# A change to a kernel

A Trainium2 kernel in raw Bass. Each change is traced through the code before it is run; then its result is given, and at the end why.

## The inputs

From the reference program:

~~~python
D_MODEL = 1024
BATCH = 1
SEQ = 512
DEPTH = 2
GRID_W = 64
CTX_LEN = 256
HEAD_DIM = 64
GQA_Q_HEADS = 8
GQA_KV_HEADS = 2
GQA_GROUP = GQA_Q_HEADS // GQA_KV_HEADS
DIFF_HEADS = 4
DIFF_V_DIM = 2 * HEAD_DIM
CONV_CH = 512
CONV_WIDTH = 31
D_FF = -(-8 * D_MODEL // (3 * 256)) * 256
Q_BLOCK = 128
ROPE_THETA = 10000.0
EPS = 1e-6
ATTN_SCALE = HEAD_DIM ** -0.5
GQA_Q_W = GQA_Q_HEADS * HEAD_DIM
GQA_KV_W = GQA_KV_HEADS * HEAD_DIM
DIFF_QK_W = DIFF_HEADS * 2 * HEAD_DIM
DIFF_V_W = DIFF_HEADS * DIFF_V_DIM
CONV_IN_W = 2 * CONV_CH
IN_WIDTHS = (GQA_Q_W, GQA_KV_W, GQA_KV_W, DIFF_QK_W, DIFF_QK_W, DIFF_V_W, CONV_IN_W)
D_IN = sum(IN_WIDTHS)
IN_OFFSETS = tuple(int(v) for v in np.cumsum(IN_WIDTHS)[:-1])
N_BRANCH = 3
kernel_name = "hybrid_gqa_diffattn_conformer_prefix_dit"
~~~

The reference program's inputs, by name, type and shape:

~~~text
x: float32 [1, 512, 1024]
c: float32 [1, 1024]
ctx: float32 [1, 256, 1024]
c_ctx: float32 [1024]
w_mod: float32 [2, 1024, 6144]
b_mod: float32 [2, 6144]
g_norm1: float32 [2, 1024]
w_in: float32 [2, 1024, 3328]
w_gate: float32 [2, 1024, 3072]
b_gate: float32 [2, 3072]
g_q_gqa: float32 [2, 64]
g_k_gqa: float32 [2, 64]
g_q_diff: float32 [2, 64]
g_k_diff: float32 [2, 64]
lambda_q1: float32 [2, 64]
lambda_k1: float32 [2, 64]
lambda_q2: float32 [2, 64]
lambda_k2: float32 [2, 64]
g_subln: float32 [2, 128]
w_dw: float32 [2, 31, 512]
b_dw: float32 [2, 512]
g_conv_ln: float32 [2, 512]
b_conv_ln: float32 [2, 512]
w_a: float32 [2, 512, 1024]
w_b: float32 [2, 512, 1024]
w_c: float32 [2, 512, 1024]
w_out: float32 [2, 1024, 1024]
g_norm2: float32 [2, 1024]
w_ffn_in: float32 [2, 1024, 5632]
w_ffn_out: float32 [2, 2816, 1024]
~~~

## The kernel

This version passes the check below. Parts that the changes do not touch are left out, as marked.

~~~python
from contextlib import ExitStack, contextmanager
import math
import numpy as np
import concourse.bass as bass
from concourse import mybir
F32 = mybir.dt.float32
F32R = mybir.dt.float32r
ALU = mybir.AluOpType
ACT = mybir.ActivationFunctionType
AX_X = mybir.AxisListType.X
P = 128
D = 1024
KC = D // P
DEPTH = 2
LAT, CTX = 512, 256
TOK = LAT + CTX
# ... lines 17 to 25 left out
D_FF = 2816
FC = D_FF // P
IN_TILES = 26
GROUPS = [(0, 8), (8, 8), (16, 6)]
# ... lines 30 to 35 stand in the diff
V_G = V_BMOD + DEPTH * 6 * KC * 2
V_BGATE = V_G + DEPTH * 2 * KC * 2
V_GQK = V_BGATE + DEPTH * 24
V_GSUB = V_GQK + DEPTH * 4
V_BDW = V_GSUB + DEPTH
V_GLN = V_BDW + DEPTH * CC
V_BLN = V_GLN + DEPTH * CC
V_LAM = V_BLN + DEPTH * CC
VECS = V_LAM + DEPTH * 4 * HEAD
K_COS, K_SIN, K_ONES, K_BLOCK, K_ID = 0, LAT, 2 * LAT, 2 * LAT + P, 2 * LAT + 2 * P
CONSTS = 2 * LAT + 3 * P
class Counts:
    def __init__(self):
        self.n, self.loops = {}, []
    def at(self, name, off=0):
        v = self.n.get(name, 0) + off
        for i, per in self.loops:
            if per.get(name):
                v = i * per[name] + v
        return v
# ... lines 56 to 63 left out
    def step(self, name, k=1):
        self.n[name] = self.n.get(name, 0) + k
    @contextmanager
    def repeat(self, eng, n, per):
        before = dict(self.n)
        with eng.Fori(0, n) as i:
            self.loops.append((i, per))
            yield i
            self.loops.pop()
        for name in set(self.n) | set(per):
            moved = self.n.get(name, 0) - before.get(name, 0)
            assert moved in (0, per.get(name, 0)), (name, moved, per.get(name, 0))
            self.n[name] = before.get(name, 0) + n * per.get(name, 0)
# ... lines 77 to 80 left out
def build(nc, xT, vecs, consts, wdw, w_mod, w_in, w_gate, w_br, w_out, w_fi, w_fo, out):
    x_next = nc.dram_tensor("x_next", (P, KC, LAT), F32).ap()
    with ExitStack() as ctx:
        def sb(name, shape, dt):
            return ctx.enter_context(nc.sbuf_tensor(name, shape, dt))
        sems = {}
        def S(name):
# ... lines 88 to 95 stand in the diff
        X = sb("X", [P, KC, TOK], F32)
        M = sb("M", [P, KC * TOK + 768], F32)
        U = sb("U", [P, CC * UW], F32)
        G = sb("G", [P, TOK], F32)
        T = sb("T", [P, TOK], F32)
        R = sb("R", [P, TOK], F32)
        V = sb("V", [P, VECS], F32)
        K = sb("K", [P, CONSTS], F32)
        WDW = sb("WDW", [P, DEPTH, CC, 4 * TAPS4], F32)
        MOD = sb("MOD", [P, DEPTH, 6, KC, 2], F32)
        A = sb("A", [P, DEPTH, 2, KC, 2], F32)
        SCX = sb("SCX", [P, KC, P], F32R)
        NEGLAM = sb("NEGLAM", [P, DEPTH], F32)
# ... lines 109 to 116 left out
        QK = RB[:, 0:4 * TOK].rearrange("p (w s t) -> p w s t", w=2, s=2)
        VT = RB[:, 4 * TOK:6 * TOK].rearrange("p (s k d) -> p s k d", s=2, k=6)
# ... lines 119 to 121 left out
        MM = M[:, 0:KC * TOK].rearrange("p (k t) -> p k t", k=KC)
# ... lines 123 to 131 left out
        ps = lambda n, w: ctx.enter_context(nc.psum_tensor(n, [P, w], F32))
        acc = [ps("acc0", 512), ps("acc1", 512)]
        aux = [ps("aux0", 512), ps("aux1", 512)]
        sco = [ps("sco0", 1024), ps("sco1", 1024)]
        def n_tok(l):
            return TOK if l == 0 else LAT
# ... lines 138 to 147 left out
        nr = lambda l: len(ranges(l, False))
# ... lines 149 to 154 left out
        def per_diff(l):
            return dict(tile=4, acc=2 * nr(l) + 4 + 2 * nb(l), aux=2 + 2 + 2 + aux_att(l),
# ... lines 157 to 159 left out
        def mod_here(l, b=None, g=None):
            return l == 0 and (b is not None or g < 2)
        def with_mod(per, here):
            return dict(per, tile=per["tile"] + 2, mod=1) if here else per
        def per_merge(l, b):
            return with_mod(dict(tile=2, acc=2 * nr(l)), mod_here(l, b=b))
        def per_out(l):
            return dict(tile=2, acc=2 * nr(l))
# ... lines 168 to 173 stand in the diff
                eng.wait_ge(S(f"{kind}_free{b}"), n + 2)
        def conv_width(l):
            return UW - TAPS if l == 0 else LAT
# ... lines 177 to 182 left out
        X1 = X[:, :, :].rearrange("p k t -> p (k t)")
# ... lines 184 to 189 left out
        def _(sp):
            c = Counts()
            def tile(src, n):
                s, _ = c.pair("tile")
                dst = STG[:, s, 0:n]
                sp.wait_ge(S("w_split"), 2 * c.at("tile") + 2)
                sp.dma_start(dst, src).then_inc(S(f"w_load{s}"), 16)
# ... lines 197 to 207 stand in the diff
                with c.repeat(sp, 4, per_gqa(l)) as j:
                    for s in range(2):
                        tile(w_in[l, j * 2 + (2 + s)], KC * P)
                with c.repeat(sp, 4, per_diff(l)) as h:
                    for s in range(4):
                        tile(w_in[l, h * 4 + (10 + s)], KC * P)
                for b in range(3):
                    with c.repeat(sp, KC, per_merge(l, b)) as j:
                        if mod_here(l, b=b):
                            tile(w_mod[j + (MOD_FIRST + b * KC), 0], KC * P)
                        tile(w_gate[l, j + b * KC], KC * P)
                        if mod_here(l, b=b):
                            tile(w_mod[j + (MOD_FIRST + b * KC), 1], KC * P)
                        tile(w_br[l, j + b * KC], CC * P)
                    if b == 2:
                        sp.wait_ge(S("c_split"), CC * (l + 1))
                        if l == 0:
                            sp.dma_start(X[:, :, :], xT).then_inc(S("x"), 16)
                        else:
                            sp.dma_start(X[:, :, 0:LAT], x_next).then_inc(S("x"), 16)
                with c.repeat(sp, 4, per_out(l)) as j:
                    for s in range(2):
                        tile(w_out[l, j * 2 + s], KC * P)
                for g, (k0, n) in enumerate(GROUPS):
                    with c.repeat(sp, n, per_ffn(l, g)) as f:
                        for s in range(2):
                            if mod_here(l, g=g):
                                tile(w_mod[f + (MOD_GROUPS + (g + 1) * KC), s], KC * P)
                            tile(w_fi[l, f * 2 + (2 * k0 + s)], KC * P)
                    with c.repeat(sp, 4, per_out(l)) as j:
                        for s in range(2):
                            tile(w_fo[l, j * 2 + s][:, k0 * P:(k0 + n) * P], n * P)
                sp.wait_ge(S("x_done"), l + 1)
                if l == 0:
                    sp.dma_start(x_next, X[:, :, 0:LAT]).then_inc(S("saved"), 16)
                    sp.wait_ge(S("saved"), 16)
                    sp.sem_inc(S("x_saved"), 1)
                else:
                    sp.dma_start(out, X[:, :, 0:LAT]).then_inc(S("stored"), 16)
                    sp.wait_ge(S("stored"), 16)
        @block.gpsimd
        def _(pool):
            c = Counts()
            def split(n):
                s, _ = c.pair("tile")
                for h, (a, w) in enumerate(halves(n)):
                    pool.wait_ge(S("w_hi"), 2 * c.at("tile") + h + 1)
                    nc.gpsimd.tensor_tensor(WLO[:, s, a:a + w], STG[:, s, a:a + w], WHI[:, s, a:a + w].bitcast(F32),
                                            ALU.subtract).then_inc(S("w_split"), 1)
                c.step("tile")
            pool.sem_inc(S("w_split"), 4)
            nc.gpsimd.memset(U[:, :], 0.0).then_inc(S("u_zero"), 1)
            nc.gpsimd.memset(EC[:, 0:1], EPS).then_inc(S("ec"), 1)
            nc.gpsimd.memset(EC[:, 1:2], HEAD * EPS).then_inc(S("ec"), 1)
            nc.gpsimd.memset(EC[:, 2:3], 0.0).then_inc(S("ec"), 1)
# ... lines 263 to 271 stand in the diff
                with c.repeat(pool, 4, per_gqa(l)):
                    for s in range(2):
                        split(KC * P)
                with c.repeat(pool, 4, per_diff(l)):
                    for s in range(4):
                        split(KC * P)
                for b in range(3):
                    with c.repeat(pool, KC, per_merge(l, b)):
                        for m in ([KC, KC, KC, CC] if mod_here(l, b=b) else [KC, CC]):
                            split(m * P)
                with c.repeat(pool, 4, per_out(l)):
                    for s in range(2):
                        split(KC * P)
# ... lines 285 to 295 left out
        def _(pe):
# ... lines 297 to 301 left out
            def close_acc(mm):
                mm.then_inc(S("acc_full"), 1)
# ... lines 304 to 308 left out
            def close_aux(mm):
                mm.then_inc(S("aux_full"), 1)
                c.step("aux")
            def product(dst, lh, ll, rh, rl, first, last):
                nc.tensor.matmul(dst, lh, rh, start=first, stop=False)
                nc.tensor.matmul(dst, lh, rl, start=False, stop=False)
# ... lines 315 to 321 stand in the diff
                    for k in range(kn):
                        if n == 0 and k in (0, kn // 2):
# ... lines 324 to 335 stand in the diff
                s, _ = c.pair("tile")
                for k in range(4):
                    if k % 2 == 0:
                        wait_half(k // 2)
                    for w in (WHI, WLO):
                        mm = nc.tensor.matmul(sco[0][:, 0:MOD_GROUP], SCX[:, 4 * q + k, :],
                                              w[:, s, k * MOD_GROUP:(k + 1) * MOD_GROUP],
                                              start=(q == k == 0 and w is WHI), stop=(q == 1 and k == 3 and w is WLO))
                mm.then_inc(S("mod_full"), 1)
                c.step("tile")
                c.step("mod", q)
            def turn_mod():
                pe.wait_ge(S("mod_row"), c.at("mod") + 1)
                pe.wait_ge(S("mod_sum"), c.at("mod"))
                pe.sem_inc(S("pe_turn"), 1)
                for k in range(2):
                    t = nc.tensor.transpose(sco[1][:, 4 * k:4 * k + 4], MROW[:, k * P:(k + 1) * P], IDENT[0:4, 0:4])
                t.then_inc(S("mod_turned"), 1)
            def head_sums(p, n, *backs):
                wait_read(pe, c, "acc", *backs)
                for a, w in halves(n):
                    close_aux(nc.tensor.matmul(open_aux()[:, 0:w], BLOCK, XS[:, p, a:a + w], start=True, stop=True))
            def turn_v(p, *backs):
                wait_read(pe, c, "acc", *backs)
                for a in range(2):
                    dst = open_aux()
                    for k in range(3):
                        t = nc.tensor.transpose(dst[:, k * P:(k + 1) * P], XG[:, p, (3 * a + k) * P:(3 * a + k + 1) * P], IDENT)
                    close_aux(t)
            def score(side, q, k0):
# ... lines 366 to 368 left out
                for a, w, o in ([(0, LAT, 0), (LAT, CTX, LAT)] if k0 == 0 else [(LAT, CTX, 0)]):
                    mm = product(sco[s][:, o:o + w], QK[h, 0, 0, q:q + P], QK[h, 0, 1, q:q + P],
                                 QK[h, 1, 0, a:a + w], QK[h, 1, 1, a:a + w], True, True)
                mm.then_inc(S("scored"), 1)
# ... lines 373 to 382 left out
            def weigh(blk, k0, since):
                wait_read(pe, c, "aux", since + 1, since + 2)
                dst = open_acc()
                for k in range(k0, 6):
                    mm = product(dst[:, 0:256], VT[:, 0, k, :], VT[:, 1, k, :],
                                 PT[:, blk % 2, 0, k, :], PT[:, blk % 2, 1, k, :], k == k0, k == 5)
                close_acc(mm)
            def sub_sums(blk):
                wait_read(pe, c, "acc", 1)
                close_acc(nc.tensor.matmul(open_acc()[:, 0:256], ONES, OSQ[:, blk % 3, :], start=True, stop=True))
            def norm_sums(n, src):
# ... lines 394 to 418 stand in the diff
                        c.step("qk", 1)
# ... lines 420 to 432 stand in the diff
                            wait_read(pe, c, "aux", 1, 2)
                        items = attention_items(l, maps)
                        ahead = 2 if maps == 1 else 1
# ... lines 436 to 455 left out
                for b in range(3):
                    for j in range(1):
                        with c.repeat(pe, KC, per_merge(l, b)):
                            if mod_here(l, b=b):
                                mod_half(0)
                            tile(KC, H, slim)
                            if mod_here(l, b=b):
# ... lines 463 to 469 stand in the diff
                            c.step("lsum")
                            pe.wait_ge(S("lsum"), c.at("lsum"))
                            for a, w in conv_halves(l):
                                close_acc(nc.tensor.matmul(open_acc()[:, 0:w], ONES, U[:, a:a + w], start=True, stop=True))
                with c.repeat(pe, 4, per_out(l)):
                    for s in range(2):
                        tile(KC, H, slim, ready=("msplit", KC * l))
                norm(l, 1, n)
                for g, (k0, m) in enumerate(GROUPS):
                    with c.repeat(pe, m, per_ffn(l, g)):
                        for s in range(2):
# ... lines 481 to 487 stand in the diff
        @block.scalar
        def _(act):
            c = Counts()
# ... lines 491 to 500 left out
            def settle():
                act.sem_inc(S("act_turn"), 1)
            def hi(n=KC * P, acc=0, modt=0):
                s, k = c.pair("tile")
                act.wait_ge(S(f"w_load{s}"), k * 16 + 16)
                act.wait_ge(S("acc_full"), c.at("acc") + (acc + 1))
                act.wait_ge(S("mod_full"), c.at("modt") + (modt + 1))
                for a, w in halves(n):
                    nc.scalar.activation(WHI[:, s, a:a + w], STG[:, s, a:a + w], ACT.Copy).then_inc(S("w_hi"), 1)
                c.step("tile")
            def fn(dst, src, f, sem=None, **kw):
                ins = nc.scalar.activation(dst, src, f, **kw)
                if sem:
                    ins.then_inc(S(sem), 1)
                return ins
            def exp_set():
                nc.scalar.preload_act_table_set("natural_log_exp_and_others")
            def evac_norm(l, p, rngs, g):
                for a, w in rngs:
                    b = wait_acc()
                    fn(XG[:, p, a:a + w], acc[b][:, 0:w], ACT.Identity, scale=V[:, V_GQK + 4 * l + g:V_GQK + 4 * l + g + 1], bias=EC[:, 2:3], sem="xgw")
                    fn(XS[:, p, a:a + w], acc[b][:, 0:w], ACT.Square, sem=f"acc_free{b}")
            def finish_norm(p, n, is_q):
# ... lines 524 to 528 left out
                fn(R[:, 0:n], R[:, 0:n], ACT.Exp, scale=-0.5, sem="rs")
# ... lines 530 to 532 left out
                fn(QK[:, 0 if is_q else 1, 0, 0:n], XG[:, p, 0:n], ACT.Copy, sem="qhi")
                c.step("qk")
            def evac_v(p, rngs):
                for a, w in rngs:
                    b = wait_acc()
                    fn(XG[:, p, a:a + w], acc[b][:, 0:w], ACT.Copy, sem=f"acc_free{b}")
            def finish_v():
                for a in range(2):
                    b = wait_aux()
                    fn(VT[:, 0, 3 * a:3 * a + 3, :], v4(aux[b], 0, 3, P), ACT.Copy, sem="vhi")
# ... lines 543 to 551 left out
            def evac_conv_g(p, rngs):
                for a, w in rngs:
                    b = wait_acc()
                    fn(XS[:, p, a:a + w], acc[b][:, 0:w], ACT.Sigmoid, sem=f"acc_free{b}")
            def exp(k, k0):
                s, _ = c.pair("sc")
                slot = k % 4
                n = TOK if k0 == 0 else CTX
                act.wait_ge(S("max"), c.at("sc") + 1)
                fn(PR[:, slot, 0:n], sco[s][:, 0:n], ACT.Exp, bias=NM[:, slot:slot + 1], accum_out=L[:, slot:slot + 1], sem="exp")
                c.step("sc")
            def turned_hi(blk, half, k0):
                for a in range(2 if k0 == 0 else 1):
# ... lines 565 to 567 left out
                    fn(PT[:, blk % 2, 0, kk, half * P:half * P + P], v4(aux[b], 0, m, P), ACT.Copy, sem="pth")
            def mod_row():
                act.wait_ge(S("mod_turned"), c.at("mod") + 1)
                act.wait_ge(S("mod_full"), c.at("modt", 2) + 1)
# ... lines 572 to 584 stand in the diff
                    act.wait_ge(S(f"acc_free{b}"), c.pair("acc", -1)[1] + 2)
                fn(R[:, 0:n], R[:, 0:n], ACT.Exp, scale=-0.5, sem="nrs")
                for j in range(KC):
                    c.step("ntm")
                    act.wait_ge(S("ntm"), c.at("ntm"))
                    for a, w, s in stream_pieces(0, n):
                        sh = MOD[:, l, SH1 if k == 0 else SH2, j, s:s + 1]
                        fn(MM[:, j, a:a + w], MM[:, j, a:a + w], ACT.Identity, scale=A[:, l, k, j, s:s + 1], bias=sh, sem="naf")
                        c.step("naf")
                    act.wait_ge(S("naf"), c.at("naf"))
                    fn(H[:, 0, j, 0:n], MM[:, j, 0:n], ACT.Copy, sem="nhi")
            act.sem_inc(S("exp"), 2)
            act.sem_inc(S("acc_free0"), 1)
            act.sem_inc(S("acc_free1"), 1)
            act.sem_inc(S("aux_free0"), 1)
            act.sem_inc(S("aux_free1"), 1)
            act.wait_ge(S("vecs"), 16)
            act.wait_ge(S("ec"), 3)
            act.sem_inc(S("mod_row"), 1)
            act.sem_inc(S("acc_full"), 1)
            act.sem_inc(S("mod_full"), 1)
            act.sem_inc(S("mod_turned"), 1)
            fn(SC[:, :, :], v4(V, V_C, KC, 2), ACT.Silu, sem="silu_c")
            act.wait_ge(S("silu_c"), 1)
            act.wait_ge(S("scx_zero"), 1)
            fn(SCX[:, :, 0:2], SC[:, :, :], ACT.Copy, sem="scx_hi")
            exp_set()
            c.step("lam", 2)
# ... lines 613 to 630 stand in the diff
                evac_norm(l, 1, wide, 1)
                hi()
                evac_v(0, wide)
                hi()
                finish_norm(1, TOK, False)
# ... lines 636 to 638 left out
                with c.repeat(act, 4, per_gqa(l)) as j:
                    act.wait_ge(S("qk"), c.at("qk"))
                    evac_norm(l, 0, slim, 0)
                    hi()
# ... lines 643 to 647 left out
                    for i, (hp, q, k0, blk) in enumerate(items):
# ... lines 649 to 651 left out
                        if (i % 2 == 0 and i) or i == len(items) - 1:
# ... lines 653 to 657 left out
                            fn(X[rows, j, q0:q0 + 256], acc[b][rows, 0:256], ACT.Copy, sem=f"acc_free{b}")
                with c.repeat(act, 4, per_diff(l)) as h:
# ... lines 660 to 679 left out
                    def sub(w):
                        b = wait_acc()
                        q0 = items[2 * w][1]
                        fn(T[:, q0:q0 + 256], acc[b][:, 0:256], ACT.Ln, scale=1.0 / P, bias=EC[:, 0:1], sem=f"acc_free{b}")
                        act.wait_ge(S(f"acc_free{b}"), c.pair("acc", -1)[1] + 2)
                        fn(T[:, q0:q0 + 256], T[:, q0:q0 + 256], ACT.Exp, scale=-0.5, sem="orr")
                    for i, (_, q, k0, blk) in enumerate(items):
# ... lines 687 to 690 left out
                        fn(PR[:, slot, 0:nk], PR[:, slot, 0:nk], ACT.Copy, scale=RLN[:, i % 2:i % 2 + 1], sem="pb")
# ... lines 692 to 695 left out
                        if (i % 2 == 0 and i) or i == len(items) - 1:
# ... lines 697 to 702 left out
                            fn(X[:, h + 4, q0:q0 + 256], acc[b][:, 0:256], ACT.Copy, sem="oraw")
                            fn(OSQ[:, w % 3, :], acc[b][:, 0:256], ACT.Square, sem=f"acc_free{b}")
                    sub(nb(l) - 1)
                act.wait_ge(S("od"), 4 * nb(0) * (l > 0) + 4 * nb(l))
                for k in range(KC):
                    fn(BR[:, 0, k, 0:n], X[:, k, 0:n], ACT.Copy, sem="bhi")
                for b in range(3):
# ... lines 710 to 716 left out
                    with c.repeat(act, KC, per_merge_act(l, b)) as j:
# ... lines 718 to 720 left out
                        for i, (a, w) in enumerate(slim):
# ... lines 722 to 725 left out
                            fn(G[:, a:a + w], acc[b_][:, 0:w], ACT.Sigmoid,
                               bias=V[:, bass.ds(j + (V_BGATE + 24 * l + 8 * b), 1)], sem=f"acc_free{b_}")
# ... lines 728 to 736 left out
                    if b == 1:
# ... lines 738 to 740 left out
                        for ch in range(CC):
                            c.step("lcen")
                            act.wait_ge(S("lcen"), c.at("lcen"))
                            fn(US(l, ch), XC(l, ch), ACT.Square, sem="lsq")
                        for a, w in conv_halves(l):
                            b_ = wait_acc()
                            fn(U[:, UW + a:UW + a + w], acc[b_][:, 0:w], ACT.Ln, scale=1.0 / CONV_CH, bias=EC[:, 0:1], sem=f"acc_free{b_}")
                            act.wait_ge(S(f"acc_free{b_}"), c.pair("acc", -1)[1] + 2)
                        fn(U[:, UW:UW + w0], U[:, UW:UW + w0], ACT.Exp, scale=-0.5, sem="lrs")
                        for ch in range(CC):
# ... lines 751 to 753 left out
                            fn(XC(l, ch), XC(l, ch), ACT.Silu, scale=V[:, V_GLN + o:V_GLN + o + 1], bias=V[:, V_BLN + o:V_BLN + o + 1], sem="lsw")
                            c.step("lsw")
                            act.wait_ge(S("lsw"), c.at("lsw"))
                            for s, o, m in conv_pieces(0, n):
                                fn(BR[:, 0, ch, s:s + m], X1[:, ch * XW + o:ch * XW + o + m], ACT.Copy, sem="chi")
                c.step("mdone", 1)
# ... lines 760 to 771 stand in the diff
                    with c.repeat(act, m, dict(per_ffn(l, g), modt=2 * mod_here(l, g=g))) as f:
                        mods = mod_here(l, g=g)
                        if mods:
                            hi(modt=1)
                        for i, (a, w) in enumerate(slim):
# ... lines 777 to 779 left out
                            fn(G[:, a:a + w], acc[b_][:, 0:w], ACT.Silu, sem=f"acc_free{b_}")
                            if mods and i == 0:
                                hi(acc=nr(l) - 1, modt=1)
                        if mods:
                            hi(modt=2)
                            mod_row()
                        else:
                            hi()
                        for i, (a, w) in enumerate(slim):
                            if i == len(slim) - 1:
                                hi(acc=1)
                            c.step("acc")
                            wait_read(act, c, "acc", 1)
# ... lines 793 to 802 stand in the diff
            def wait_acc():
                b, n = c.pair("acc")
                dve.wait_ge(S("acc_full"), c.at("acc") + 2)
                c.step("acc")
                return b
            def own(name, ins, k=1):
                ins.then_inc(S(name), 1)
                c.step(name)
                dve.wait_ge(S(name), c.at(name))
            def tt(dst, a, b, op):
                return nc.vector.tensor_tensor(dst, a, b, op)
            def heads(p, n, nrs, is_q):
                c.step("acc", nrs)
                wait_read(dve, c, "acc", *range(1, nrs + 1))
                dve.sem_inc(S("dve_turn"), 1)
                own("rope", nc.vector.stream_shuffle(G[:, 0:LAT], XG[:, p, 0:LAT], [(k + 16) % 32 for k in range(32)]))
                tt(G[:, 0:LAT], G[:, 0:LAT], SIN, ALU.mult).then_inc(S("rope"), 1)
                tt(XG[:, p, 0:LAT], XG[:, p, 0:LAT], COS, ALU.mult).then_inc(S("rope"), 1)
                c.step("rope", 2)
                dve.wait_ge(S("rope"), c.at("rope"))
                tt(XG[:, p, 0:LAT], XG[:, p, 0:LAT], G[:, 0:LAT], ALU.add).then_inc(S("rope2"), 1)
# ... lines 824 to 827 left out
                tt(XG[:, p, 0:n], XG[:, p, 0:n], R[:, 0:n], ALU.mult).then_inc(S("y"), 1)
# ... lines 829 to 833 left out
                tt(QK[:, w, 1, 0:n], XG[:, p, 0:n], QK[:, w, 0, 0:n].bitcast(F32), ALU.subtract).then_inc(S("qk"), 1)
# ... lines 835 to 843 left out
            def maximum(k, k0):
# ... lines 845 to 847 left out
                nc.vector.tensor_reduce(NM[:, k % 4:k % 4 + 1], sco[s][:, 0:n], AX_X, ALU.max, negate=True).then_inc(S("max"), 1)
# ... lines 849 to 860 left out
            def mod_group(g):
                c.step("mod")
                dve.wait_ge(S("mod_turned"), c.at("mod") + 1)
                dst = MOD1[:, bass.ds(g * 4, 4)].rearrange("p (k s) -> p k s", s=2)
                src = v4(sco[1], 0, 2, 4)
                bias = V[:, bass.ds(g * 4 + V_BMOD, 4)].rearrange("p (k s) -> p k s", s=2)
                tt(dst, src[:, :, 0:2], bias, ALU.add).then_inc(S("mod_part"), 1)
                dve.wait_ge(S("mod_part"), c.at("mod"))
                tt(dst, src[:, :, 2:4], dst, ALU.add).then_inc(S("mod_sum"), 1)
            def norm(l, k, n):
                dve.wait_ge(S("mod_sum"), c.at("mod") + 1)
                nc.vector.scalar_tensor_tensor(
# ... lines 873 to 883 stand in the diff
                    c.step("nhi")
                    dve.wait_ge(S("nhi"), c.at("nhi"))
                    tt(H[:, 1, j, 0:n], MM[:, j, 0:n], H[:, 0, j, 0:n].bitcast(F32), ALU.subtract).then_inc(S("h_ready"), 1)
                for j in range(KC):
                    tt(MM[:, j, 0:n], X[:, j, 0:n], R[:, 0:n], ALU.mult).then_inc(S("ntm"), 1)
# ... lines 889 to 892 left out
            def residual(l, j, rngs, part, final=None):
                for a, w in rngs:
                    b = wait_acc()
                    ps_ = stream_pieces(a, w)
                    for k, (s, m, st) in enumerate(ps_):
# ... lines 898 to 903 stand in the diff
                    dve.wait_ge(S(f"acc_free{b}"), n + 2)
            for name in ("madd", "glu", "mod_sum", "mid_chunks", "mid_half"):
                dve.sem_inc(S(name), 1)
# ... lines 907 to 912 left out
            tt(SCX[:, :, 2:4], SC[:, :, :], SCX[:, :, 0:2].bitcast(F32), ALU.subtract).then_inc(S("scx"), 1)
            for l in range(DEPTH):
                for m in range(2):
                    o = V_LAM + (l * 4 + m * 2) * HEAD
                    tt(G[:, (2 * l + m) * HEAD:(2 * l + m + 1) * HEAD], V[:, o:o + HEAD], V[:, o + HEAD:o + 2 * HEAD], ALU.mult).then_inc(S("lam_mul"), 1)
            dve.wait_ge(S("lam_mul"), 4)
            for i in range(4):
                nc.vector.tensor_reduce(LM[:, i:i + 1], G[:, i * HEAD:(i + 1) * HEAD], AX_X, ALU.add).then_inc(S("lam"), 1)
            dve.wait_ge(S("lam_exp"), 1)
            for l in range(DEPTH):
                init = 0.8 - 0.6 * math.exp(-0.3 * l)
                tt(LM[:, 12 + l:13 + l], LM[:, 9 + 2 * l:10 + 2 * l], LM[:, 8 + 2 * l:9 + 2 * l], ALU.subtract).then_inc(S("lam_sub"), 1)
                dve.wait_ge(S("lam_sub"), l + 1)
                nc.vector.tensor_scalar(NEGLAM[:, l:l + 1], LM[:, 12 + l:13 + l], -init, None, ALU.add).then_inc(S("lam_neg"), 1)
                nc.vector.tensor_scalar(GS[:, l:l + 1], V[:, V_GSUB + l:V_GSUB + l + 1], 1.0 - init, None, ALU.mult).then_inc(S("lam_neg"), 1)
# ... lines 928 to 936 stand in the diff
                n = n_tok(l)
                norm(l, 0, TOK)
                c.step("aux", 2)
                heads(1, TOK, 2, False)
                c.step("acc", 2)
                values()
                with c.repeat(dve, 4, per_gqa(l)) as j:
                    c.step("aux", 2)
                    heads(0, n, nr(l), True)
                    c.step("acc", nr(l) + 2 * nb(l))
# ... lines 947 to 960 left out
                with c.repeat(dve, 4, per_diff(l)) as h:
# ... lines 962 to 968 left out
                    for i, (a, w) in enumerate(slim):
                        c.step("acc")
                        wait_read(dve, c, "acc", 1)
                        for s, o, m in conv_pieces(a, w):
                            u = U[:, bass.ds(h * UW + (PAD + o), m)]
                            tt(u, u, XS[:, 1, s:s + m], ALU.mult).then_inc(S("glu"), 1)
# ... lines 975 to 978 left out
                    def sub(w):
# ... lines 980 to 983 left out
                        nc.vector.scalar_tensor_tensor(o, o, GS[:, l:l + 1], T[:, q0:q0 + 256], ALU.mult, ALU.mult).then_inc(S("od"), 1)
                    for i, (_, q, k0, blk) in enumerate(items):
# ... lines 986 to 989 left out
                        tt(RLN[:, i % 2:i % 2 + 1], RL[:, s + 1:s + 2], NEGLAM[:, l:l + 1], ALU.mult).then_inc(S("rl"), 1)
# ... lines 991 to 995 left out
                        nc.vector.scalar_tensor_tensor(PR[:, s, 0:nk], PR[:, s, 0:nk], RL[:, s:s + 1], PR[:, s + 1, 0:nk],
                                                       ALU.mult, ALU.add).then_inc(S("pn"), 1)
# ... lines 998 to 1005 left out
                for k in range(KC):
                    c.step("bhi")
                    dve.wait_ge(S("bhi"), c.at("bhi"))
                    tt(BR[:, 1, k, 0:n], X[:, k, 0:n], BR[:, 0, k, 0:n].bitcast(F32), ALU.subtract).then_inc(S("bsplit"), 1)
                def merge(b, j):
                    c.step("acc", nr(l))
                    for a, w in slim:
                        wait_read(dve, c, "acc", nr(l))
                        b_ = wait_acc()
                        if b == 0:
                            tt(MM[:, j, a:a + w], G[:, a:a + w], acc[b_][:, 0:w], ALU.mult).then_inc(S(f"acc_free{b_}"), 1)
                        else:
                            dve.wait_ge(S("madd"), c.at("madd") + 1)
                            tt(T[:, a:a + w], G[:, a:a + w], acc[b_][:, 0:w], ALU.mult).then_inc(S(f"acc_free{b_}"), 1)
                            dve.wait_ge(S(f"acc_free{b_}"), c.pair("acc", -1)[1] + 2)
                            tt(MM[:, j, a:a + w], MM[:, j, a:a + w], T[:, a:a + w], ALU.add).then_inc(S("madd"), 1)
# ... lines 1022 to 1038 left out
                tt(sum_, XC(l, 0), XC(l, 1), ALU.add).then_inc(S("lad"), 1)
                c.step("lad")
                for ch in (2, 3):
                    dve.wait_ge(S("lad"), c.at("lad"))
                    tt(sum_, sum_, XC(l, ch), ALU.add).then_inc(S("lad" if ch == 2 else "lsum"), 1)
                    if ch == 2:
                        c.step("lad")
                for i, (a, w) in enumerate(conv_halves(l)):
                    b_ = wait_acc()
                    for ch in range(CC):
                        o = X1[:, ch * XW + a:ch * XW + a + w]
                        ins = nc.vector.scalar_tensor_tensor(o, acc[b_][:, 0:w], -1.0 / CONV_CH, o, ALU.mult, ALU.add)
                        ins.then_inc(S(f"acc_free{b_}") if ch == CC - 1 else S("lc0"), 1)
                    dve.wait_ge(S(f"acc_free{b_}"), c.pair("acc", -1)[1] + 2)
                for ch in range(CC):
                    dve.sem_inc(S("lcen"), 1)
# ... lines 1055 to 1063 left out
                for ch in range(CC):
                    tt(XC(l, ch), XC(l, ch), U[:, UW:UW + w0], ALU.mult).then_inc(S("lnx"), 1)
                for ch in range(CC):
                    for s, o, m in conv_pieces(0, n):
                        c.step("chi")
                        dve.wait_ge(S("chi"), c.at("chi"))
                        last = s + m == n
                        tt(BR[:, 1, ch, s:s + m], X1[:, ch * XW + o:ch * XW + o + m],
                           BR[:, 0, ch, s:s + m].bitcast(F32), ALU.subtract).then_inc(S("c_split" if last else "clo"), 1)
# ... lines 1073 to 1075 left out
                with c.repeat(dve, KC, dict(per_merge(l, 2), madd=nr(l))) as j:
                    if mod_here(l, b=2):
                        mod_group(j + (MOD_FIRST + 2 * KC))
                    merge(2, j)
                dve.wait_ge(S("madd"), c.at("madd") + 1)
                dve.sem_inc(S("mdone"), 1)
                for k in range(KC):
                    c.step("mhi")
# ... lines 1084 to 1094 stand in the diff
                        if mod_here(l, g=g):
                            mod_group(f + (MOD_GROUPS + (g + 1) * KC))
                        c.step("acc", nr(l))
                        for i, (a, w) in enumerate(slim):
                            wait_read(dve, c, "acc", nr(l))
                            b_ = wait_acc()
                            name = "mid_chunks" if i == len(slim) - 1 else "mid_half"
                            dve.wait_ge(S(name), c.at(name) + 1)
                            tt(T[:, a:a + w], G[:, a:a + w], acc[b_][:, 0:w], ALU.mult).then_inc(S(f"acc_free{b_}"), 1)
                            c.step("midh")
                            dve.wait_ge(S("midh"), c.at("midh"))
# ... lines 1106 to 1114 stand in the diff
    import concourse.bacc as _bacc
    from concourse.bass_utils import run_bass_kernel_spmd as _run
    a = {k: np.asarray(v) for k, v in inputs.items()}
# ... lines 1118 to 1130 left out
    w_in = tiles(a["w_in"][:, :, order])
# ... lines 1132 to 1134 left out
    w_mod = np.ascontiguousarray(a["w_mod"].reshape(DEPTH, 2, 4, P, MOD_GROUPS, MOD_GROUP).transpose(0, 4, 1, 3, 2, 5)
                                 .reshape(DEPTH * MOD_GROUPS, 2, P, D))
    x_all = np.concatenate([a["x"][0], a["ctx"][0]], axis=0)
    xT = np.ascontiguousarray(x_all.T.reshape(KC, P, TOK).transpose(1, 0, 2))
# ... lines 1139 to 1167 left out
    ins = {k: nc.dram_tensor("in_" + k, v.shape, F32, kind="ExternalInput").ap() for k, v in arrays.items()}
# ... lines 1169 to 1173 left out
~~~

## The check

Each version is built for the chip and then run in the instruction-level simulator with its race detector on. The run must end, and the outputs must be finite and agree with the reference within bounds. A version can fail by a data race, a semaphore race, a deadlock, NaN or inf, wrong values, a read of memory that it has not written, or a refusal by the build. The simulator fills memory that was never written with NaN and refuses most reads of bytes that still belong to an earlier tile.

## Change 1, to the kernel above

~~~diff
--- before.py
+++ after.py
@@ -30,6 +30,7 @@
 MOD_GROUP = 256
 MOD_GROUPS = 6 * D // MOD_GROUP
 MOD_FIRST = 2 * D // MOD_GROUP
+MOD_PARTS = 4
 SH1, SC1, GT1, SH2, SC2, GT2 = range(6)
 V_C = 0
 V_BMOD = V_C + KC * 2
@@ -88,8 +89,11 @@
             if name not in sems:
                 sems[name] = ctx.enter_context(nc.semaphore("s_" + name))
             return sems[name]
-        H = sb("H", [P, 2, KC, TOK], F32R)
-        RB = sb("RB", [P, 2 * KC * TOK], F32R)
+        with nc.sbuf_tensor("WM", [P, MOD_FIRST * 2 * D], F32) as WM:
+            pass
+        HR = sb("HR", [P, 2 * 2 * KC * TOK], F32R)
+        H = HR[:, 0:2 * KC * TOK].rearrange("p (s k t) -> p s k t", s=2, k=KC)
+        RB = HR[:, 2 * KC * TOK:]
         WHI = sb("WHI", [P, 2, KC * P], F32R)
         WLO = sb("WLO", [P, 2, KC * P], F32R)
         STG = sb("STG", [P, 2, KC * P], F32)
@@ -168,6 +172,8 @@
         def per_ffn(l, g):
             return with_mod(dict(tile=2, acc=2 * nr(l), midh=nr(l), mid_chunks=1, mid_half=nr(l) - 1),
                             mod_here(l, g=g))
+        def squares_after(l, g):
+            return l == 0 and g == len(GROUPS) - 1
         def wait_read(eng, c, kind, *backs):
             for back in backs:
                 b, n = c.pair(kind, -back)
@@ -197,11 +203,12 @@
                 c.step("tile")
             sp.dma_start(V[:, :], vecs).then_inc(S("vecs"), 16)
             sp.dma_start(K[:, :], consts).then_inc(S("consts"), 16)
+            sp.dma_start(X[:, :, :], xT).then_inc(S("x"), 16)
+            for part in range(MOD_PARTS):
+                m = MOD_FIRST // MOD_PARTS * 2
+                sp.dma_start(WM[:, part * m * D:(part + 1) * m * D].rearrange("p (t k) -> p t k", t=m),
+                             w_mod[part * m // 2:(part + 1) * m // 2].rearrange("g q p k -> p (g q) k")).then_inc(S(f"mod_load{part}"), 16)
             sp.dma_start(WDW[:, :, :, 0:TAPS], wdw).then_inc(S("wdw"), 16)
-            sp.dma_start(X[:, :, :], xT).then_inc(S("x"), 16)
-            with c.repeat(sp, MOD_FIRST, dict(tile=2)) as i:
-                for q in range(2):
-                    tile(w_mod[i, q], KC * P)
             for l in range(DEPTH):
                 tile(w_in[l, 0], KC * P)
                 tile(w_in[l, 1], KC * P)
@@ -263,9 +270,6 @@
             nc.gpsimd.memset(WDW[:, :, :, TAPS:4 * TAPS4], 0.0).then_inc(S("wdw_zero"), 1)
             nc.gpsimd.memset(SCX[:, :, :].bitcast(F32), 0.0).then_inc(S("scx_zero"), 1)
             nc.gpsimd.memset(T[:, :], 0.0).then_inc(S("t_zero"), 1)
-            with c.repeat(pool, MOD_FIRST, dict(tile=2)):
-                split(KC * P)
-                split(KC * P)
             for l in range(DEPTH):
                 split(KC * P)
                 split(KC * P)
@@ -315,7 +319,7 @@
                 return nc.tensor.matmul(dst, ll, rh, start=False, stop=last)
             def wait_half(h):
                 pe.wait_ge(S("w_split"), 2 * c.at("tile") + (h + 5))
-            def tile(kn, moving, rngs, ready=None, between=None):
+            def tile(kn, moving, rngs, ready=None, between=None, late=None):
                 s, _ = c.pair("tile")
                 for n, (a, w) in enumerate(rngs):
                     dst = open_acc()
@@ -324,12 +328,23 @@
                             wait_half(k // (kn // 2))
                         if ready and n == 0:
                             pe.wait_ge(S(ready[0]), ready[1] + k + 1)
-                        if between and n == len(rngs) - 1 and k == kn // 2:
+                        if between and n == 0 and k == kn // 4:
                             between()
+                        if late and n == len(rngs) - 1 and k == kn // 2:
+                            late()
                         mm = product(dst[:, 0:w], WHI[:, s, k * P:(k + 1) * P], WLO[:, s, k * P:(k + 1) * P],
                                      moving[:, 0, k, a:a + w], moving[:, 1, k, a:a + w], k == 0, k == kn - 1)
                     close_acc(mm)
                 c.step("tile")
+            def mod_whole(g):
+                pe.wait_ge(S("mod_row"), c.at("mod") + 1)
+                for q in range(2):
+                    for k in range(4):
+                        mm = nc.tensor.matmul(sco[0][:, 0:MOD_GROUP], SCX[:, 4 * q + k, :].bitcast(F32),
+                                              WM[:, bass.ds(g * (2 * D) + (q * D + k * MOD_GROUP), MOD_GROUP)],
+                                              start=(q == k == 0), stop=(q == 1 and k == 3))
+                    mm.then_inc(S("mod_full"), 1)
+                c.step("mod")
             def mod_half(q):
                 if q == 0:
                     pe.wait_ge(S("mod_row"), c.at("mod") + 1)
@@ -394,25 +409,27 @@
                 for a, w in halves(n):
                     close_acc(nc.tensor.matmul(open_acc()[:, 0:w], ONES, src[:, a:a + w], start=True, stop=True))
             def norm(l, k, n):
-                c.step("nadd", KC if (l, k) == (0, 0) else KC - 1)
+                c.step("nadd", KC)
                 pe.wait_ge(S("nadd"), c.at("nadd"))
-                norm_sums(n, T if (l, k) == (0, 0) else MM[:, 0, :])
+                norm_sums(n, T)
             def attention_items(l, maps):
                 if maps == 1:
                     return [(hp, q, k0, hp * nb(l) + n) for hp in range(2) for q, k0, n in qtiles(l)]
                 return [(0, q, k0, n) for q, k0, n in qtiles(l)]
             pe.wait_ge(S("consts"), 16)
             pe.wait_ge(S("scx"), 1)
-            with c.repeat(pe, MOD_FIRST, dict(tile=2, mod=1)):
-                mod_half(0)
-                mod_half(1)
-                turn_mod()
+            for part in range(MOD_PARTS):
+                m = MOD_FIRST // MOD_PARTS
+                pe.wait_ge(S(f"mod_load{part}"), 16)
+                with c.repeat(pe, m, dict(mod=1)) as g:
+                    mod_whole(g + part * m)
+                    turn_mod()
             for l in range(DEPTH):
                 norm(l, 0, TOK)
                 wide, slim = ranges(l, True), ranges(l, False)
                 n = n_tok(l)
                 tile(KC, H, wide, ready=("h_ready", 2 * KC * l))
-                tile(KC, H, wide, between=lambda: head_sums(1, TOK, 2, 3))
+                tile(KC, H, wide, between=lambda: head_sums(1, TOK, 1, 2))
                 turn_v(0, 1, 2)
                 for maps, per in ((1, per_gqa(l)), (2, per_diff(l))):
                     if maps == 1:
@@ -420,13 +437,13 @@
                     with c.repeat(pe, 4, per):
                         if maps == 1:
                             tile(KC, H, slim)
-                            tile(KC, H, slim, between=lambda: head_sums(0, n, *range(nr(l), 2 * nr(l))))
+                            tile(KC, H, slim, between=lambda: head_sums(0, n, *range(1, nr(l) + 1)))
                             c.step("qk", 1)
                         else:
                             tile(KC, H, slim)
-                            tile(KC, H, wide, between=lambda: head_sums(0, n, *range(2, 2 + nr(l))))
-                            tile(KC, H, wide, between=lambda: head_sums(1, TOK, 2, 3))
-                            tile(KC, H, slim, between=lambda: turn_v(0, nr(l), nr(l) + 1))
+                            tile(KC, H, wide, between=lambda: head_sums(0, n, *range(1, nr(l) + 1)))
+                            tile(KC, H, wide, between=lambda: head_sums(1, TOK, 1, 2))
+                            tile(KC, H, slim, between=lambda: turn_v(0, 1, 2))
                             c.step("qk", 2)
                         pe.wait_ge(S("qk"), c.at("qk"))
                         if maps == 2:
@@ -463,7 +480,7 @@
                                 mod_half(1)
                             tile(CC, BR[:, :, 4 * (b % 2):4 * (b % 2) + 4, :], slim,
                                  ready=(("bsplit", 8 * l + 4 * b) if b < 2 else ("c_split", CC * l)),
-                                 between=turn_mod if mod_here(l, b=b) else None)
+                                 late=turn_mod if mod_here(l, b=b) else None)
                     if b == 1:
                         w = LAT if l == 0 else LAT // 2
                         for k in range(2):
@@ -481,7 +498,7 @@
                             if mod_here(l, g=g):
                                 mod_half(s)
                             tile(KC, H, slim, ready=(("h_ready", 2 * KC * l + KC) if s == 0 and g == 0 else None),
-                                 between=turn_mod if s == 1 and mod_here(l, g=g) else None)
+                                 late=turn_mod if s == 1 and mod_here(l, g=g) else None)
                     with c.repeat(pe, 4, per_out(l)):
                         for s in range(2):
                             tile(m, BR, slim, ready=("mid_chunks", 1 + FC * l + k0) if s == 0 else None)
@@ -572,13 +589,14 @@
                 fn(MROW, sco[0][0:4, 0:MOD_GROUP], ACT.Copy, sem="mod_row")
                 c.step("mod")
                 c.step("modt", 2)
+            def square_x(j, l):
+                wait_read(act, c, "acc", *range(1, nr(l) + 1))
+                settle()
+                fn(MM[:, j, 0:n_tok(l)], X[:, j, 0:n_tok(l)], ACT.Square, sem="nsq")
             def per_merge_act(l, b):
                 return dict(per_merge(l, b), modt=2 * mod_here(l, b=b))
             def norm(l, k, n):
                 exp_set()
-                if (l, k) != (0, 0):
-                    for j in range(KC):
-                        fn(MM[:, j, 0:n], X[:, j, 0:n], ACT.Square, sem="nsq")
                 for i, (a, w) in enumerate(halves(n)):
                     b = wait_acc()
                     fn(R[:, a:a + w], acc[b][:, 0:w], ACT.Ln, scale=1.0 / D, bias=EC[:, 0:1], sem=f"acc_free{b}")
@@ -613,18 +631,14 @@
             act.wait_ge(S("lam"), 4)
             fn(LM[:, 8:12], LM[:, 0:4], ACT.Exp, sem="lam_exp")
             act.wait_ge(S("x"), 16)
+            with c.repeat(act, MOD_FIRST, dict(mod=1, modt=2)) as i:
+                fn(MM[:, i, :], X[:, i, :], ACT.Square, sem="nsq")
+                mod_row()
             hi()
             hi()
-            with c.repeat(act, MOD_FIRST, dict(tile=2, mod=1, modt=2)) as i:
-                fn(MM[:, i, :], X[:, i, :], ACT.Square, sem="nsq")
-                hi(modt=1)
-                hi(modt=2)
-                mod_row()
             for l in range(DEPTH):
                 wide, slim = ranges(l, True), ranges(l, False)
                 n = n_tok(l)
-                if l:
-                    act.wait_ge(S("x_done"), l)
                 norm(l, 0, TOK)
                 if l:
                     act.wait_ge(S("glu"), c.at("glu") + 1)
@@ -760,12 +774,12 @@
                 act.wait_ge(S("mdone"), c.at("mdone"))
                 for k in range(KC):
                     fn(H[:, 0, k, 0:n], MM[:, k, 0:n], ACT.Copy, sem="mhi")
-                with c.repeat(act, 4, per_out(l)):
+                act.wait_ge(S("msplit"), KC * (l + 1))
+                with c.repeat(act, 4, per_out(l)) as j:
                     for s in range(2):
                         hi(acc=nr(l))
                         c.step("acc", nr(l))
-                c.step("xres", 1)
-                act.wait_ge(S("xres"), c.at("xres"))
+                        square_x(j * 2 + s, l)
                 norm(l, 1, n)
                 nc.scalar.preload_act_table_set("silu_and_others")
                 for g, (k0, m) in enumerate(GROUPS):
@@ -793,10 +807,14 @@
                             settle()
                             fn(BR[:, 0, f, a:a + w], T[:, a:a + w], ACT.Copy, sem="midh")
                     last = l == DEPTH - 1 and g == len(GROUPS) - 1
-                    with c.repeat(act, 3 if last else 4, per_out(l)):
+                    if squares_after(l, g):
+                        act.wait_ge(S("h_ready"), 2 * KC * (l + 1))
+                    with c.repeat(act, 3 if last else 4, per_out(l)) as j:
                         for s in range(2):
                             hi(acc=nr(l))
                             c.step("acc", nr(l))
+                            if squares_after(l, g):
+                                square_x(j * 2 + s, l)
         @block.vector
         def _(dve):
             c = Counts()
@@ -873,11 +891,6 @@
                     A[:, l, k, :, :], MOD[:, l, SC1 if k == 0 else SC2, :, :], 1.0,
                     v4(V, V_G + (2 * l + k) * KC * 2, KC, 2), ALU.add, ALU.mult).then_inc(S("mod_gain"), 1)
                 c.step("acc", 2)
-                if (l, k) != (0, 0):
-                    for j in range(1, KC):
-                        dve.wait_ge(S("nsq"), c.at("nsq", j + 1))
-                        own("nadd", tt(MM[:, 0, 0:n], MM[:, 0, 0:n], MM[:, j, 0:n], ALU.add))
-                    c.step("nsq", KC)
                 c.step("nrs")
                 dve.wait_ge(S("nrs"), c.at("nrs"))
                 def lo(j):
@@ -898,6 +911,12 @@
                         nc.vector.scalar_tensor_tensor(
                             X[:, j, s:s + m], acc[b][:, s - a:s - a + m], MOD[:, l, part, j, st:st + 1],
                             X[:, j, s:s + m], ALU.mult, ALU.add).then_inc(S(f"acc_free{b}" if k == len(ps_) - 1 else "xpart"), 1)
+            def clear_sum():
+                own("tclear", nc.vector.memset(T[:, :], 0.0))
+            def add_squares(j, n):
+                c.step("nsq")
+                dve.wait_ge(S("nsq"), c.at("nsq"))
+                own("nadd", tt(T[:, 0:n], T[:, 0:n], MM[:, j, 0:n], ALU.add))
             def all_evacuated():
                 for back in (1, 2):
                     b, n = c.pair("acc", -back)
@@ -928,9 +947,7 @@
             dve.wait_ge(S("lam_neg"), 4)
             dve.wait_ge(S("t_zero"), 1)
             with c.repeat(dve, MOD_FIRST, dict(mod=1, nsq=1, nadd=1)) as i:
-                c.step("nsq")
-                dve.wait_ge(S("nsq"), c.at("nsq"))
-                own("nadd", tt(T[:, :], T[:, :], MM[:, i, :], ALU.add))
+                add_squares(i, TOK)
                 mod_group(i)
             for l in range(DEPTH):
                 wide, slim = ranges(l, True), ranges(l, False)
@@ -1084,11 +1101,12 @@
                     dve.wait_ge(S("mhi"), c.at("mhi"))
                     tt(H[:, 1, k, 0:n], MM[:, k, 0:n], H[:, 0, k, 0:n].bitcast(F32), ALU.subtract).then_inc(S("msplit"), 1)
                 dve.wait_ge(S("x"), 16 * (l + 2))
-                with c.repeat(dve, 4, per_out(l)) as j:
+                clear_sum()
+                with c.repeat(dve, 4, dict(per_out(l), nsq=2, nadd=2)) as j:
                     for s in range(2):
                         residual(l, j * 2 + s, slim, GT1)
+                        add_squares(j * 2 + s, n)
                 all_evacuated()
-                dve.sem_inc(S("xres"), 1)
                 norm(l, 1, n)
                 for g, (k0, m) in enumerate(GROUPS):
                     with c.repeat(dve, m, per_ffn(l, g)) as f:
@@ -1106,9 +1124,17 @@
                             ins = tt(BR[:, 1, f, a:a + w], T[:, a:a + w], BR[:, 0, f, a:a + w].bitcast(F32), ALU.subtract)
                             ins.then_inc(S(name), 1)
                             c.step(name)
-                    with c.repeat(dve, 4, per_out(l)) as j:
+                    squares = squares_after(l, g)
+                    if squares:
+                        dve.wait_ge(S("mid_chunks"), c.at("mid_chunks") + 1)
+                        if nr(l) > 1:
+                            dve.wait_ge(S("mid_half"), c.at("mid_half") + 1)
+                        clear_sum()
+                    with c.repeat(dve, 4, dict(per_out(l), nsq=2 * squares, nadd=2 * squares)) as j:
                         for s in range(2):
                             residual(l, j * 2 + s, slim, GT2)
+                            if squares:
+                                add_squares(j * 2 + s, n)
                     all_evacuated()
                 dve.sem_inc(S("x_done"), 1)
 def kernel(**inputs):
~~~

### Trace

1. The diff, hunk by hunk.
- `MOD_PARTS = 4`.
- `WM` is opened and closed before `HR`; `H` and `RB` become slices of `HR`.
- `squares_after` is true only for l=0, g=2.
- SP: the X load moves up; four `WM` DMAs on `mod_load0..3`; the 16 `w_mod` staging tiles go.
- Pool: the 16 matching splits go.
- PE `tile`: `between` fires at n=0, k=kn//4; `late` takes the old point; `mod_whole` is added.
- PE `norm`: 8 `nadd` each time, T as source; mod loop in four parts; backs of `head_sums`/`turn_v` renumbered; `turn_mod` passed as `late`.
- ACT: `square_x`; squares leave `norm`; `x_done` and `xres` waits go; a `msplit` and a `h_ready` wait arrive.
- DVE: `clear_sum`, `add_squares`; the sum leaves `norm`.

2. Space and aliasing. MOD_FIRST = 2048/256 = 8, so `WM` is 8·2·1024·4 = 64 KiB. `HR` is 24576·4 = 96 KiB, equal to the old H (48) plus RB (48). `WM` is closed before `HR` opens, so it presumably lies on all of H and the first 4096 elements of RB (QK's 3072 and 1024 of VT). Can H be written while PE still reads `WM`? ACT's first H write follows `naf`, which follows DVE's `ntm`, which follows `dve.wait_ge(S("mod_sum"), c.at("mod") + 1)` = 9. The ninth count needs the last `mod_turned`, hence the last `mod_row`, hence the last `mod_full`. QK and VT come later still. Ordered. What the builder does with a handle used after its scope is not printed and is not charged.

3. `WM` load. On SP m = 8//4·2 = 4. Part 0 fills elements 0..4095 from `w_mod[0:2]`, and part 3 fills 12288..16383 from `w_mod[6:8]`. Tile (g,q) starts at (2g+q)·1024. PE reads `g*(2*D) + q*D + k*256`: g=7, q=1, k=3 ends at 16384, in bounds. Each part has its own semaphore, waited at 16, as the Trainium skill asks for DMAs in flight together. PE's m=2 gives g = i + 2·part, matching the loaded parts.

4. Is the new matmul legal? The operands are SBUF fp32 (`SCX...bitcast(F32)` and `WM`), and the output is 256 fp32 in one bank of sco[0]. The start flag is on the first only, stop on the eighth. Rows 0..3 hold hi and lo products, summed in `mod_group` as before.

5. Mod handshake. Trip 0: PE needs `mod_row` ≥ 1, given by ACT's start increment. `mod_full` goes 1 to 3; ACT waits 3 and writes MROW, `mod_row`=2; PE, with `mod` stepped, waits 2, and `mod_sum` ≥ 1. Trip 4 (part 2, i=0): waits 5, then 6. Trip 7: 8, then 9, with `mod_full` 17. After the loop `hi()` waits `mod_full` ≥ 17 and `acc_full` ≥ 1, both reached. The tile count drops by 16 on SP, Pool, PE and ACT alike, so slot parity is kept; tiles 0 and 1 are now `w_in[0,0]` and `w_in[0,1]`.

6. Moved `between`. At n=0 the open tile has closed nothing, so backs 1,2 are the previous wide tile. The old point with two ranges had one closure, giving 2,3. GQA: `range(nr, 2nr)` is 2,3 or 1, becoming 1,2 or 1. Diff likewise; `turn_v(0, nr, nr+1)` becomes 1,2 after a wide tile. The renumbering is right if `close_acc` steps `acc`; its tail is left out, but the old numbers require that.

7. Could PE now block on something that needs the first range of its own tile? At the start, ACT does `evac_norm` on tile 0, `hi()`, then `evac_v`; `head_sums` needs only that `evac_norm` and two free aux banks. In the diff loop the aux banks of the second `head_sums` and of `turn_v` come from the previous `finish_norm`, whose place is left out. The printed evacuators run over all ranges in one go. If `finish_norm` stood behind the current tile's evacuation, the old point in the last range would have blocked too. For a tile with one range only k=4 becomes k=2, with no closure between. No printed line makes a cycle.

8. `square_x` against DVE, l=0, j=0, s=0. PE closes two ranges; DVE `residual` updates X and increments `acc_free` on each range's last piece; ACT's `hi(acc=2)` has passed, `acc` steps 2, and `wait_read` on backs 1,2 waits for those increments. It writes MM[:,0]; `nsq` 9 releases `add_squares`, and `nadd` becomes 9. Middle trip, tile 4: `nsq` 13. Last: `nsq` 16, and PE waits `nadd` ≥ 16. Does a cycle arise? DVE waits for the square of a tile whose residual it has already issued; ACT waits for nothing later. It does not. An earlier piece of a range, marked only by `xpart`, precedes the waited piece on VectorE's strict FIFO queue; the removed `xres` path likewise followed only `acc_free` waits.

9. MM reuse. In the out loop MM was read by ACT's H copy and DVE's lo part; `act.wait_ge(S("msplit"), KC * (l + 1))` covers the latter. In FFN group 2, `h_ready` ≥ 16 means both norms' lo parts of layer 0 are done. PE no longer reads MM. `ntm` rewrites MM on DVE after its own `nadd` waits.

10. T reuse. Before the out loop, T's last printed users are the merge adds, closed by `madd` + 1. Before FFN group 2's clear, `mid_chunks` + 1 and `mid_half` + 1 close DVE's subtracts, and `midh` closes ACT's read. `own("tclear", ...)` is waited. PE's read of T in `norm_sums` precedes `nrs`, for which DVE waits before touching T again.

11. Coverage. norm(1,0) sums TOK = 768 columns; its squares use n_tok(0) = 768. norm(0,1) uses 768, norm(1,1) 512. Totals: `nsq` and `nadd` reach 8, 16, 24, 32 on both sides. The ACT loop of 3 trips is l=1, g=2, where `squares_after` is false.

12. Removed waits. `xres` and `x_done` guarded ACT's squares; `wait_read` replaces them. ACT's next R write follows `acc_full` of the sums, which follows the last `nadd`. ACT's attention writes into X must follow the SP save; the wait on `x_saved` is in left-out lines and its name is untouched.

13. Weighing. No fault follows from the printed lines. The riskiest access is ACT's H write over `WM`, closed by DVE's `mod_sum` wait; next is the earlier `between`, whose `acc` waits concern only the preceding tile. The forecast is that the version passes, with residual risk in the left-out diff-loop order and the closed `WM` handle.

Verdict before the run: it passes the check (chance of passing: 79 in 100).

### Result

The version deadlocked.

~~~text
DeadlockException: Deadlock detected!
simulate(): machine quiescent with 9 timeline(s) still parked — deadlock:
  Core 0: SP waits for DVE, DVE waits for ACT, ACT waits for SP.
  The program has branches, so an instruction said to be still to come may never run.
  Core 0: SP is stuck at I-651 (DMACopy, kernel.py:249): s_x_done (Sem112) is 0 and must be >= 1. DVE I-11397 (EventSemaphore, just before kernel.py:890) would add 1, but comes 16 instructions after I-11341, where DVE is stuck; 1 more instruction would add to it.
  Core 0: DVE is stuck at I-11341 (RegisterAlu, just before kernel.py:831): s_nsq (Sem148) is 22 and must be >= 23. ACT I-8361 (Activation, kernel.py:529) adds 1 on each pass of its loop, and ACT is stuck in that loop at I-13111; 3 more instructions would add to it.
  Core 0: ACT is stuck at I-13111 (FusedRegOps, just before kernel.py:526): s_w_load0 (Sem109) is 1840 and must be >= 1856. SP I-655 (DMACopy, kernel.py:202) would add 16, but comes 2 instructions after I-651, where SP is stuck; 13 more instructions would add to it.
  Core 0: PE is stuck at I-5138 (EventSemaphore, just before kernel.py:410): s_nadd (Sem128) is 22 and must be >= 24. DVE I-11339 (TensorTensor, kernel.py:831) adds 1 on each pass of its loop, and DVE is stuck in that loop at I-11341; 3 more instructions would add to it.
~~~

## Trying a fix

ACT splits weights two tiles ahead, so in the last `w_fo` trip of layer 0 its two `hi(acc=nr(l))` calls want `w_in[1, 0]` and `w_in[1, 1]`. SP loads these only after `x_done` ≥ 1. ACT therefore waits for `s_w_load0` 1856 at 1840, before the seventh square. DVE has issued that residual and waits for `s_nsq` 23 at 22 in `add_squares`; `x_done` stands behind it. PE's `nadd` 24 at 22 is a consequence. The change's `square_x` and `add_squares` in this loop made `x_done` depend on ACT's squares in the same loop. The repair tried here frees both lookahead loads from `x_done`. Swapping `hi` and `square_x` leaves the first `hi` before the eighth square, so SP's order is changed. The `w_out` loop's lookahead loads have no such wait.

~~~diff
--- before.py
+++ after.py
@@ -210,7 +210,7 @@
                              w_mod[part * m // 2:(part + 1) * m // 2].rearrange("g q p k -> p (g q) k")).then_inc(S(f"mod_load{part}"), 16)
             sp.dma_start(WDW[:, :, :, 0:TAPS], wdw).then_inc(S("wdw"), 16)
+            tile(w_in[0, 0], KC * P)
+            tile(w_in[0, 1], KC * P)
             for l in range(DEPTH):
-                tile(w_in[l, 0], KC * P)
-                tile(w_in[l, 1], KC * P)
                 with c.repeat(sp, 4, per_gqa(l)) as j:
                     for s in range(2):
@@ -245,4 +245,7 @@
                         for s in range(2):
                             tile(w_fo[l, j * 2 + s][:, k0 * P:(k0 + n) * P], n * P)
+                if l + 1 < DEPTH:
+                    tile(w_in[l + 1, 0], KC * P)
+                    tile(w_in[l + 1, 1], KC * P)
                 sp.wait_ge(S("x_done"), l + 1)
                 if l == 0:
~~~

Both `hi` calls now find their tiles, the last two squares run, and `x_done` follows. Tile order, counts and slots stay the same, and `tile` still waits on `w_split` until the staging slot is free, so no staging byte is overwritten early. The save of X still waits for `x_done`. Layer 1 was never reached, so a fault in its norms or in left-out lines may still show; passing is likely. Chance of passing: 85 in 100.

The patched version passed the check.

The run confirms that moving both loads ahead of the `x_done` wait removes the cycle, and it shows no second fault; the patched version was not run on a chip. The try's "Layer 1 was never reached" is too wide: PE stood at the `nadd` 24 wait of layer 1's first norm, while SP, ACT and DVE were still in layer 0. This cures the fault and keeps all of the change. It adds no order that matters: the splits these loads await already precede `x_done`. Deferring the two lookahead `hi` calls past the last square on ACT would be another place; no run tested that.

## Why change 1 failed

SP, ACT and DVE each take their instructions in order, so a circle of waits among SP, ACT and DVE cannot open by itself; the code and the message give this. Before change 1, ACT's squares came later, in `norm`, and DVE's output loop did not wait for them, so `x_done`, which already needed ACT's conversions of the `w_fo` tiles, could arrive while ACT waited in `hi` for the next layer's tiles. A chip would hang too: the Trainium skill (Debugging Trainium Hangs) lists unsatisfiable semaphore waits as a cause of hangs.

The trace in hindsight. Step 8 failed. It says "ACT waits for nothing later. It does not." The `hi(acc=nr(l))` in front of `square_x` was treated as already passed, without asking which tile it converts. The trips were run by hand only for the first output loop, where the next weights follow with no `x_done` wait between. Layer 0's group 2 loop, touched on in steps 9 and 10, was never run to its last trip.

The printed code showed it: two `hi()` calls ahead of the layer loop, eight in the output loop, and SP's `x_done` wait between the last `w_fo` tile and the next layer's first `w_in` tile.

Step 11's totals of `nsq` are right as arithmetic but do not show that increments 23 and 24, in layer 0's group 2 loop, can occur. Step 12 looked at the removed ACT wait on `x_done` only as a guard of the squares and did not follow SP's own wait on it. Step 13's "No fault follows from the printed lines" is false. The counts of steps 3 and 5 hold.

To carry over. When a wait on an engine that prefetches is added inside a loop, run the last trips with the prefetch lead: name the tile each prefetch asks for, and check that its load is not held behind a semaphore that can be raised only after the added wait has passed.
